# A change to a kernel

A Trainium2 kernel in raw Bass. Each change is traced through the code before it is run; then its result is given, and at the end why.

## The inputs

From the reference program:

~~~python
D_MODEL = 2048
BATCH = 1
SEQ = 256
DEPTH = 1
EPS = 1e-6
CHUNK = 128
A_GROUPS = 8
A_WIDTH = 1024
A_GROUP_DIM = A_WIDTH // A_GROUPS
B_WIDTH = 1024
SHORT_CONV = 3
ATTN_HEADS = 8
ATTN_HEAD_DIM = 128
C_WIDTH = ATTN_HEADS * ATTN_HEAD_DIM
IDX_HEADS = 16
IDX_HEAD_DIM = 64
TOPK_MAX = 256
Q_BLOCK = 128
NUM_BUCKETS = 32
MAX_DISTANCE = 128
NEG_INF = -1e30
SECTION_SIZES = (
    A_WIDTH, A_WIDTH, A_WIDTH,
    B_WIDTH, B_WIDTH, B_WIDTH, B_WIDTH,
    C_WIDTH, C_WIDTH, C_WIDTH, C_WIDTH,
    IDX_HEADS * IDX_HEAD_DIM, IDX_HEAD_DIM, IDX_HEADS,
    D_MODEL, D_MODEL, D_MODEL,
)
IN_COLS = 18512
kernel_name = "hybrid_gated_sgu_shortconv_dsa"
_drawn_inputs = setup_inputs
def setup_inputs(seed: int = 0) -> dict:
    key = jax.random.key(seed)
    ks = jax.random.split(key, 14)
    f32 = jnp.float32
    nrm = lambda k, shape, s: jax.random.normal(k, shape, f32) * s
    return {
        "x": nrm(ks[0], (BATCH, SEQ, D_MODEL), 1.0),
        "norm_g": 1.0 + nrm(ks[1], (DEPTH, D_MODEL), 0.02),
        "w_in": nrm(ks[2], (DEPTH, D_MODEL, IN_COLS), D_MODEL ** -0.5),
        "a_ws": nrm(ks[3], (DEPTH, A_GROUPS, CHUNK, CHUNK), CHUNK ** -0.5),
        "a_b": 1.0 + nrm(ks[4], (DEPTH, A_GROUPS, CHUNK), 0.1),
        "b_conv": nrm(ks[5], (DEPTH, SHORT_CONV, B_WIDTH), SHORT_CONV ** -0.5),
        "p_a": nrm(ks[6], (DEPTH, A_WIDTH, D_MODEL), A_WIDTH ** -0.5),
        "p_b": nrm(ks[7], (DEPTH, B_WIDTH, D_MODEL), B_WIDTH ** -0.5),
        "p_c": nrm(ks[8], (DEPTH, C_WIDTH, D_MODEL), C_WIDTH ** -0.5),
        "w_o": nrm(ks[9], (DEPTH, D_MODEL, D_MODEL), D_MODEL ** -0.5),
        "rel_bias": nrm(ks[10], (NUM_BUCKETS, ATTN_HEADS), 0.5),
        "final_g": 1.0 + nrm(ks[11], (D_MODEL,), 0.02),
    }
def setup_inputs(seed=0):
    import zlib
    import numpy as np
    out = dict(_drawn_inputs(seed))
    spreads = {}
    factors = {'norm_g': 3.01, 'final_g': 8.444, 'a_b': 5.079, 'rel_bias': 4.338}
    for name, (base, spread) in spreads.items():
        noise = np.random.default_rng([zlib.crc32(name.encode()), seed]).standard_normal(out[name].shape)
        drawn = base * np.exp(spread * noise) if base else spread * noise
        out[name] = __import__('jax').numpy.asarray(drawn.astype(out[name].dtype))
    for name, factor in factors.items():
        out[name] = (out[name] * factor).astype(out[name].dtype)
    return out
~~~

## The kernel

This version passes the check below. Parts that the changes do not touch are left out, as marked.

~~~python
from contextlib import ExitStack
import concourse.bass as bass
from concourse import mybir
F32 = mybir.dt.float32
F32R = mybir.dt.float32r
ACT = mybir.ActivationFunctionType
ALU = mybir.AluOpType
AX_X = mybir.AxisListType.X
P = 128
SEQ = 256
D = 2048
T = SEQ // P
KD = D // P
WIDTH = 1024
KW = WIDTH // P
HEADS = 8
IDX_HEADS = 16
IDX_DIM = 64
TOPK = 64
BUCKETS = 32
MAX_DISTANCE = 128
TAPS = 3
EPS = 1e-6
NEG = -1e30
TAKEN = -3e38
SCALE = float(P) ** -0.5
N = 512
RING = 4
KS = 2
SUB = KD // KS
SUBP = KW // KS
A_U, A_V, A_Z = 0, 1024, 2048
B_G, B_C, B_X, B_Z = 3072, 4096, 5120, 6144
C_Q, C_K, C_V, C_Z = 7168, 8192, 9216, 10240
I_Q, I_K = 11264, 12288
G_A, G_B, G_C = 12368, 14416, 16464
IKW = IDX_DIM + IDX_HEADS
# ... lines 38 to 52 left out
SUBO = SUBP0 + 4 * 3 * SUBP
SUBS = SUBO + 4 * SUB
CH1, CH2, CH3, CH4, CH5, CH6, CH7, CHP, CHO = 1, 5, 13, 15, 19, 27, 35, 37, 49
Q, K, V, BG, BX, BZ = 0, 2, 4, 6, 8, 10
EARLY = 12
CZ, IQ, BC, AZ, YB, AU, AV, GB, GC, GA = 0, 2, 2, 2, 2, 4, 6, 6, 10, 14
KEEP = 18
def trunk(nc, x, norm_g, w_in, a_ws, a_b, b_conv, p_a, p_b, p_c, w_o, rel_bias, final_g,
          identity, flip, buckets, out):
    table_dram = nc.dram_tensor("bias_table", (HEADS, N), F32).ap()
# ... lines 63 to 65 left out
    x_v = x[0].rearrange("(t p) d -> p t d", p=P)
    out_v = out[0].rearrange("(t p) d -> p t d", p=P)
    with ExitStack() as ctx:
        def sb(name, shape, dt=F32):
            return ctx.enter_context(nc.sbuf_tensor(name, shape, dt))
        def sem(name):
            return ctx.enter_context(nc.semaphore(name))
        raw = sb("raw", [P, RING, KS * N])
        wh = sb("wh", [P, RING, KS * N], F32R)
        wl = sb("wl", [P, RING, KS * N], F32R)
        hh = sb("hh", [P, KD, SEQ], F32R)
        hl = sb("hl", [P, KD, SEQ], F32R)
        guard = nc.sbuf_tensor("early", [P, T, EARLY * N], F32)
        early = guard.__enter__()
# ... lines 80 to 82 left out
        keep = sb("keep", [P, T, KEEP * N])
        ws_t = sb("ws_t", [P, KW, P])
        ident = sb("ident", [P, P])
        ik_t = sb("ik_t", [P, SEQ])
        iw = sb("iw", [P, T, IDX_HEADS])
        ab_t = sb("ab_t", [P, KW])
        conv_t = sb("conv_t", [P, TAPS, KW])
        stats = sb("stats", [P, 48])
        psum = ctx.enter_context(nc.psum_tensor("psum", [P, 8, N], F32))
        acc = [psum[:, t] for t in range(T)]
        bank = [psum[:, 2 + i] for i in range(6)]
        acc_p = [[psum[:, T * b + t] for t in range(T)] for b in range(3)]
        bank_m = [psum[:, 6 + i] for i in range(2)]
        def section(buf, slot, n=2):
            return buf[:, :, slot * N:(slot + n) * N]
        def chunk(buf, slot, t):
            return buf[:, t, bass.ds(slot * N, N)]
        def block(buf, slot, i):
            return buf[:, :, bass.ds(slot * N + i * P, P)]
        def blk(ap):
            return ap.rearrange("p (a c) -> p a c", c=P)
        x_s = section(keep, 4, 4)
        g_all = keep[:, 0, 8 * N:12 * N]
        xn = section(keep, 12, 4)
        ws_s = early[:, 0, 0:KW * P]
        small = early[:, 0, 2048:2048 + P]
        onehot = early[0:BUCKETS, 0, 2560:2560 + N]
        rel = early[0:BUCKETS, 0, 3072:3072 + HEADS]
        table = early[0:HEADS, 0, 3584:3584 + N]
        flip_s = early[:, 0, 4096:4096 + P]
        ik_s = early[:, 0, 4608:4608 + T * P]
        bias_rev = keep[:, 1, 8 * N:12 * N]
        bias = keep[:, 0, 8 * N:12 * N].rearrange("p (h s) -> p h s", h=HEADS)
        bias_m = keep[:, 0, 12 * N:18 * N].rearrange("p (h s) -> p h s", h=HEADS)
# ... lines 117 to 133 left out
        x_o = section(keep, 2, 4)
        fg_all = keep[:, 0, 10 * N:14 * N]
        y_out = section(keep, 14, 4)
        ssq = stats[:, 24:32].rearrange("p (t c) -> p t c", t=T)
        var, root, inv, tmp2 = stats[:, 32:34], stats[:, 34:36], stats[:, 36:38], stats[:, 38:40]
        x_loaded = [sem(f"x_loaded{t}") for t in range(T)]
        g_loaded = sem("g_loaded")
        small_loaded = sem("small_loaded")
        raw_loaded = [sem(f"raw_loaded{s}") for s in range(RING)]
        high_split = sem("high_split")
        low_split = sem("low_split")
        sub_used = sem("sub_used")
        tile0_done = sem("tile0_done")
        evac = [sem(f"evac{t}") for t in range(T)]
        sq_done, var_done, root_done = sem("sq_done"), sem("var_done"), sem("root_done")
        norm_step = sem("norm_step")
        xn_ready, xt_done, hh_ready, hl_ready = sem("xn_ready"), sem("xt_done"), sem("hh_ready"), sem("hl_ready")
        ikw_ready, ikt_done, ikt_ready = sem("ikw_ready"), sem("ikt_done"), sem("ikt_ready")
        small_done, small_ready, ws_masked = sem("small_done"), sem("small_ready"), sem("ws_masked")
        table_done, table_ready, table_stored = sem("table_done"), sem("table_ready"), sem("table_stored")
        bias_loaded, bias_done, bias_ready = sem("bias_loaded"), sem("bias_done"), sem("bias_ready")
# ... lines 155 to 165 left out
        mt_done, mh_ready, ml_ready = sem("mt_done"), sem("mh_ready"), sem("ml_ready")
        xo_loaded, fg_loaded, ssq_ready = sem("xo_loaded"), sem("fg_loaded"), sem("ssq_ready")
        xo_ready = [sem(f"xo_ready{t}") for t in range(T)]
        xg_ready, inv_ready, stored = sem("xg_ready"), sem("inv_ready"), sem("stored")
        y_ready = [sem(f"y_ready{t}") for t in range(T)]
        block_ = ctx.enter_context(nc.Block())
        @block_.sync
        def _(sp):
            for t in range(T):
                sp.dma_start(x_s[:, t], x_v[:, t]).then_inc(x_loaded[t], 16)
                if t == 0:
                    sp.dma_start(g_all, norm_g.to_broadcast([P, D])).then_inc(g_loaded, 16)
            for n in range(2):
                sp.dma_start(raw[:, n, 0:KW * IKW].rearrange("p (k c) -> p k c", k=KW),
                             w_in_v[:, n * KW:(n + 1) * KW, I_K:I_K + IKW]).then_inc(raw_loaded[n], 16)
            def load(n, slot, k0, weights, col):
                sp.wait_ge(low_split, n - RING + 1)
                sp.dma_start(raw[:, slot].rearrange("p (k c) -> p k c", k=KS),
                             weights[:, k0:k0 + KS, bass.ds(col, N)]).then_inc(raw_loaded[slot], 16)
            for g in range(2):
                sp.dma_start(raw[:, 2 + g].rearrange("p (k c) -> p k c", k=KS),
                             w_in_v[:, KS * g:KS * g + KS, C_Z:C_Z + N]).then_inc(raw_loaded[2 + g], 16)
            for g in range(2, SUB):
                load(SUB1 + g, (SUB1 + g) % RING, KS * g, w_in_v, C_Z)
            for g in range(SUB):
                load(SUB1 + SUB + g, (SUB1 + g) % RING, KS * g, w_in_v, C_Z + N)
            first = SUB1 + 2 * SUB
            for col, count in PHASE1[1:] + PHASE2 + PHASE3 + PHASE4 + PHASE5 + PHASE6 + PHASE7:
                with sp.Fori(0, count) as c:
                    for g in range(SUB):
                        load(first + SUB * c + g, (SUB1 + g) % RING, KS * g, w_in_v, col + N * c)
                first += SUB * count
            with sp.Fori(0, 4) as j:
                for b in range(3):
                    for g in range(SUBP):
                        n = SUBP * b + g
                        load(SUBP0 + 3 * SUBP * j + n, (SUB1 + n) % RING, KS * g, p_v[b], N * j)
            sp.wait_ge(yt_done, 8)
            sp.wait_ge(yl_ready, 12)
            sp.dma_start(x_o, x_v).then_inc(xo_loaded, 16)
            with sp.Fori(0, 4) as j:
                for g in range(SUB):
                    load(SUBO + SUB * j + g, (SUB1 + g) % RING, KS * g, w_o_v, N * j)
            sp.wait_ge(merge_ready, 4 * T)
            sp.dma_start(fg_all, final_g.unsqueeze(0).to_broadcast([P, D])).then_inc(fg_loaded, 16)
            for i in range(2 * T):
                t, half = i % T, slice((i // T) * WIDTH, (i // T + 1) * WIDTH)
                sp.wait_ge(y_ready[t], i // T + 1)
                sp.dma_start(out_v[:, t, half], y_out[:, t, half]).then_inc(stored, 16)
            sp.wait_ge(stored, 16 * 2 * T)
        @block_.gpsimd
        def _(pool):
            pool.dma_start(ident[:], identity).then_inc(small_loaded, 16)
            pool.dma_start(flip_s, flip).then_inc(small_loaded, 16)
            pool.dma_start(onehot, buckets).then_inc(small_loaded, 16)
            pool.dma_start(rel, rel_bias).then_inc(small_loaded, 16)
            pool.dma_start(small[0:KW], a_b[0]).then_inc(small_loaded, 16)
            pool.dma_start(small[KW:KW + TAPS * KW], b_conv[0].rearrange("r (k c) -> (r k) c", c=P)).then_inc(small_loaded, 16)
            pool.dma_start(ws_s.rearrange("p (g s) -> p g s", g=KW), a_ws[0].rearrange("g t s -> t g s")).then_inc(small_loaded, 16)
            pool.wait_ge(table_ready, 1)
            pool.dma_start(table_dram, table).then_inc(table_stored, 16)
            pool.wait_ge(table_stored, 16)
            pool.wait_ge(hl_ready, 2 * KD // 4)
            pool.dma_start(bias_rev.rearrange("p (h s) -> p h s", h=HEADS),
                           bass.AP(table_dram.tensor, 0, [[1, P], [N, HEADS], [1, SEQ]])).then_inc(bias_loaded, 16)
            pool.wait_ge(small_ready, 4)
            pool.affine_select(out=ws_t[:], in_=ws_t[:], compare_op=ALU.is_ge, fill=0.0, base=0,
                               pattern=[[0, KW], [1, P]], channel_multiplier=-1).then_inc(ws_masked, 1)
            pool.wait_ge(score_step, 1 + 4 * HEADS)
            for i, c in enumerate((0, SEQ)):
                pool.affine_select(out=score[:, c:c + P], in_=score[:, c:c + P], compare_op=ALU.is_ge, fill=NEG,
                                   base=0, pattern=[[-1, P]], channel_multiplier=1).then_inc(score_masked, 1)
            pool.wait_ge(mask_ready, 1)
            for c in (0, SEQ):
                pool.affine_select(out=mask[:, c:c + P], in_=mask[:, c:c + P], compare_op=ALU.is_ge, fill=NEG,
                                   base=0, pattern=[[-1, P]], channel_multiplier=1).then_inc(bias_masked, 1)
            pool.wait_ge(bias_masked, 2)
            pool.wait_ge(bias_ready, 4)
            for h in range(HEADS):
                pool.tensor_tensor(bias_m[:, h, 0:P], bias[:, h, P:SEQ], mask[:, 0:P], ALU.add).then_inc(bias_masked, 1)
                pool.tensor_tensor(bias_m[:, h, P:], bias[:, h], mask[:, P:], ALU.add).then_inc(bias_masked, 1)
            pool.wait_ge(fg_loaded, 16)
            for j in range(4):
                for t in range(T):
                    c = slice(j * N, (j + 1) * N)
                    pool.wait_ge(xo_ready[t], j + 1)
                    pool.tensor_tensor(y_out[:, t, c], x_o[:, t, c], fg_all[:, c], ALU.mult).then_inc(xg_ready, 1)
        @block_.scalar
        def _(act):
            def split(n, slot, turn, width=KS * N):
                act.wait_ge(raw_loaded[slot], 16 * (turn + 1))
                act.copy(wh[:, slot, 0:width], raw[:, slot, 0:width]).then_inc(high_split, 1)
            def split_ahead(base, it, per, g):
                act.wait_ge(sub_used, base + per * it + g + 1)
                split(0, (SUB1 + g) % RING, (base - SUB1) // RING + (per // RING) * it + (SUB1 + g) // RING + 1)
            def move(q, dst):
                act.wait_ge(tile0_done, q + 1)
                act.copy(dst, acc[0]).then_inc(evac[0], 1)
            for t in range(T):
                act.wait_ge(x_loaded[t], 16)
                act.activation(xn[:, t], x_s[:, t], ACT.Square, accum_out=ssq[:, t, 0:1]).then_inc(sq_done, 1)
                act.wait_ge(var_done, t + 1)
                act.activation(root[:, t:t + 1], var[:, t:t + 1], ACT.Sqrt).then_inc(root_done, 1)
            for n in range(2):
                split(n, n, 0, KW * IKW)
            for i in range(2 * KD // 4):
                t, k = i // 4, 4 * (i % 4)
                act.wait_ge(xt_done, i + 1)
                act.copy(hh[:, k:k + 4, t * P:(t + 1) * P], blk(bank[i % 6])).then_inc(hh_ready, 1)
            for n in range(2, 4):
                split(n, n, 0)
            act.wait_ge(sub_used, 1)
            split(4, 0, 1)
            act.wait_ge(sub_used, 2)
            act.wait_ge(tile0_done, 1)
            for i in range(2):
                act.copy(ik_s[:, i * IDX_DIM:(i + 1) * IDX_DIM], acc[0][:, 0:IDX_DIM]).then_inc(ikw_ready, 1)
            act.mul(iw[:, 0], acc[0][:, IDX_DIM:IKW], IDX_HEADS ** -0.5 * IDX_DIM ** -0.5).then_inc(evac[0], 1)
            split(5, 1, 1)
            act.wait_ge(small_done, 3)
            act.copy(ab_t[:], bank[2][:, 0:KW]).then_inc(small_ready, 1)
            act.copy(conv_t[:], bank[2][:, KW:KW + TAPS * KW].rearrange("p (r k) -> p r k", r=TAPS)).then_inc(small_ready, 1)
            for i in range(2):
                act.copy(ws_t[:, 4 * i:4 * i + 4], blk(bank[3 + i])).then_inc(small_ready, 1)
            act.wait_ge(table_done, 1)
            act.copy(table, bank[5][0:HEADS]).then_inc(table_ready, 1)
            act.wait_ge(ikt_done, 1)
            act.copy(ik_t[:], bank[0][:, 0:SEQ]).then_inc(ikt_ready, 1)
            with act.Fori(0, 4) as c:
                for g in range(SUB):
                    if g == SUB - 1:
# ... lines 297 to 299 left out
            for i in range(4):
                act.copy(keep[:, 0, (8 + i) * N:(9 + i) * N], bank[i]).then_inc(bias_ready, 1)
            with act.Fori(0, 8) as c:
                for g in range(SUB):
                    if g == 0:
                        act.copy(iq_s, block(keep, IQ, c)).then_inc(iq_ready, 1)
                    if g == 2:
                        act.wait_ge(iqt_done, c + 1)
                        act.copy(iq_t, bank[0][:, 0:SEQ]).then_inc(iqt_ready, 1)
                    if g == 4:
                        act.wait_ge(index_done, c + 1)
# ... lines 311 to 378 left out
            def high_merged(j, i):
                act.wait_ge(mt_done, 2 * j + i + 1)
                act.copy(hh[:, bass.ds(4 * j + 2 * i, 2)], bank_m[i].rearrange("p (k t) -> p k t", k=2)).then_inc(mh_ready, 1)
            def outputs(j, first):
                for n in range(3 * SUBP):
                    if n % SUBP == 0:
                        gate = (GC, GA, GB)[n // SUBP]
                        here = keep[:, :, bass.ds((gate + j) * N, N)]
                        act.activation(here, here, ACT.Sigmoid).then_inc(sig_ready, 1)
                    if n in (2, 3) and not first:
                        high_merged(j - 1, n - 2)
                    split_ahead(SUBP0, j, 3 * SUBP, n)
# ... lines 391 to 393 left out
            def squares(j):
                for t in range(T):
                    act.wait_ge(xo_ready[t], j + 1)
                    act.activation(part[:, t], x_o[:, t, bass.ds(j * N, N)], ACT.Square,
                                   accum_out=ssq[:, t, bass.ds(j, 1)]).then_inc(ssq_ready, 1)
            for g in range(SUB):
                if g in (2, 3):
# ... lines 401 to 409 left out
                    squares(2)
                split_ahead(SUBO, 3, SUB, g)
            squares(3)
            act.wait_ge(var_done, T + 1)
            act.activation(root, var, ACT.Sqrt).then_inc(root_done, 1)
            act.wait_ge(xg_ready, 4 * T)
            act.wait_ge(inv_ready, T + 1)
            for i in range(2):
                here = y_out[:, 0, i * WIDTH:(i + 1) * WIDTH]
                act.activation(here, here, ACT.Copy, scale=inv[:, 0:1]).then_inc(y_ready[0], 1)
        @block_.vector
        def _(dve):
            def split(n, slot, width=KS * N):
                dve.wait_ge(high_split, n + 1)
                dve.tensor_tensor(wl[:, slot, 0:width], raw[:, slot, 0:width], wh[:, slot, 0:width].bitcast(F32),
                                  ALU.subtract).then_inc(low_split, 1)
            def split_ahead(base, it, per, g):
                split(base + per * it + g + RING, (SUB1 + g) % RING)
            def move(q, last, dst):
                dve.wait_ge(sub_used, last + 1)
                dve.tensor_copy(dst, acc[1]).then_inc(evac[1], 1)
            steps, invs = [0], [0]
            def rsqrt(cols):
                v, r, i, s = (a[:, cols] for a in (var, root, inv, tmp2))
                for op in (lambda: dve.reciprocal(i, r),
                           lambda: dve.tensor_tensor(s, i, i, ALU.mult),
                           lambda: dve.tensor_tensor(s, s, v, ALU.mult),
                           lambda: dve.tensor_scalar(s, s, -0.5, 1.5, ALU.mult, ALU.add)):
                    op().then_inc(norm_step, 1)
                    steps[0] += 1
                    dve.wait_ge(norm_step, steps[0])
                invs[0] += 1
                dve.tensor_tensor(i, i, s, ALU.mult).then_inc(inv_ready, 1)
                dve.wait_ge(inv_ready, invs[0])
            for t in range(T):
                dve.wait_ge(sq_done, t + 1)
                dve.tensor_scalar(var[:, t:t + 1], ssq[:, t, 0:1], 1.0 / D, EPS, ALU.mult, ALU.add).then_inc(var_done, 1)
                dve.wait_ge(root_done, t + 1)
                dve.wait_ge(var_done, t + 1)
                rsqrt(slice(t, t + 1))
                if t == 0:
                    dve.wait_ge(g_loaded, 16)
                for i in range(4):
                    c = slice(i * N, (i + 1) * N)
                    dve.scalar_tensor_tensor(xn[:, t, c], x_s[:, t, c], inv[:, t:t + 1], g_all[:, c],
                                             ALU.mult, ALU.mult).then_inc(xn_ready, 1)
            for n in range(2):
                split(n, n, KW * IKW)
            for i in range(2 * KD // 4):
                t, k = i // 4, 4 * (i % 4)
                dve.wait_ge(hh_ready, i + 1)
                dve.tensor_tensor(hl[:, k:k + 4, t * P:(t + 1) * P], blk(bank[i % 6]),
                                  hh[:, k:k + 4, t * P:(t + 1) * P].bitcast(F32), ALU.subtract).then_inc(hl_ready, 1)
            for n in range(2, 4):
                split(n, n)
            split(4, 0)
            dve.wait_ge(sub_used, 2)
            for i in range(2):
                dve.tensor_copy(ik_s[:, P + i * IDX_DIM:P + (i + 1) * IDX_DIM], acc[1][:, 0:IDX_DIM]).then_inc(ikw_ready, 1)
            dve.tensor_scalar(iw[:, 1], acc[1][:, IDX_DIM:IKW], IDX_HEADS ** -0.5 * IDX_DIM ** -0.5, None,
                              ALU.mult).then_inc(evac[1], 1)
            split(5, 1)
            dve.memset(score, 0.0).then_inc(score_step, 1)
            with dve.Fori(0, 4) as c:
# ... lines 474 to 477 left out
            with dve.Fori(0, 8) as c:
                for g in range(SUB):
                    if g == 5:
                        for h in range(2):
                            dve.wait_ge(relu_ready, 2 * c + h + 1)
                            for t, s in enumerate((slice(0, P), slice(P, 384))):
                                if t == 0:
                                    dve.wait_ge(score_step, 4 * c + 2 * h + 1)
                                dve.scalar_tensor_tensor(score[:, s], relu[:, h, s], iw[:, t, bass.ds(2 * c + h, 1)],
                                                         score[:, s], ALU.mult, ALU.add).then_inc(score_step, 1)
                    if g == SUB - 1:
                        move(0, SUB2 + SUB * c + g, chunk(early, c, 1))
# ... lines 490 to 588 left out
            def low_merged(j, i):
                dve.wait_ge(mh_ready, 2 * j + i + 1)
                here = bass.ds(4 * j + 2 * i, 2)
                dve.tensor_tensor(hl[:, here], bank_m[i].rearrange("p (k t) -> p k t", k=2), hh[:, here].bitcast(F32),
                                  ALU.subtract).then_inc(ml_ready, 1)
            def outputs(j, first):
                for n in range(3 * SUBP):
                    if n in (2, 3) and not first:
                        low_merged(j - 1, n - 2)
                    if n % SUBP == SUBP - 1:
                        b = n // SUBP
                        gate = (GC, GA, GB)[b]
                        dst = merged if b == 0 else part
                        dve.wait_ge(sig_ready, 3 * j + b + 1)
                        dve.wait_ge(tile0_done, CHP + 3 * j + b + 1)
                        dve.tensor_tensor(dst[:, 0], acc_p[b][0], keep[:, 0, bass.ds((gate + j) * N, N)], ALU.mult).then_inc(evac[0], 1)
                        dve.wait_ge(sub_used, SUBP0 + 3 * SUBP * j + n + 1)
                        dve.tensor_tensor(dst[:, 1], acc_p[b][1], keep[:, 1, bass.ds((gate + j) * N, N)], ALU.mult).then_inc(evac[1], 1)
                        for t in range(T if b else 0):
                            dve.wait_ge(evac[t], CHP + 3 * j + b + 1)
                            if b == 2:
                                dve.wait_ge(merge_step, T * j + t + 1)
                            dve.tensor_tensor(merged[:, t], merged[:, t], part[:, t],
                                              ALU.add).then_inc(merge_step if b == 1 else merge_ready, 1)
                    split_ahead(SUBP0, j, 3 * SUBP, n)
            outputs(0, True)
            with dve.Fori(1, 4) as j:
                outputs(j, False)
            def residual(j, t):
                here = x_o[:, t, bass.ds(j * N, N)]
                dve.tensor_tensor(here, psum[:, bass.ds(T * j + t, 1)].rearrange("p a n -> p (a n)"), here,
                                  ALU.add).then_inc(xo_ready[t], 1)
            dve.wait_ge(xo_loaded, 16)
            for g in range(SUB):
# ... lines 623 to 625 left out
            with dve.Fori(1, 3) as j:
                for g in range(SUB):
                    if g == 0:
                        dve.wait_ge(sub_used, SUBO + SUB * j)
                        for t in range(T):
                            residual(j - 1, t)
                    split_ahead(SUBO, j, SUB, g)
            for g in range(SUB - RING):
                if g == 0:
                    dve.wait_ge(sub_used, SUBO + SUB * 3)
                    for t in range(T):
                        residual(2, t)
                split_ahead(SUBO, 3, SUB, g)
            dve.wait_ge(tile0_done, CHO + 4)
            residual(3, 0)
            dve.wait_ge(sub_used, SUBO + SUB * 4)
            residual(3, 1)
            dve.wait_ge(ssq_ready, T * 4)
            dve.reduce_sum(tmp2, ssq, AX_X).then_inc(norm_step, 1)
            steps[0] += 1
            dve.wait_ge(norm_step, steps[0])
            dve.tensor_scalar(var, tmp2, 1.0 / D, EPS, ALU.mult, ALU.add).then_inc(var_done, 1)
            dve.wait_ge(root_done, T + 1)
            dve.wait_ge(var_done, T + 1)
            rsqrt(slice(0, T))
            dve.wait_ge(xg_ready, 4 * T)
            for i in range(2):
                here = y_out[:, 1, i * WIDTH:(i + 1) * WIDTH]
                dve.tensor_scalar(here, here, inv[:, 1:2], None, ALU.mult).then_inc(y_ready[1], 1)
        @block_.tensor
        def _(pe):
            def product(n, slot, g, last, high, low, k0, q, width=N, ks=KS, free=None, dst=acc):
                pe.wait_ge(low_split, n + 1)
                w_h, w_l = (w[:, slot, 0:ks * width].rearrange("p (k c) -> p k c", k=ks) for w in (wh, wl))
                for t in range(T):
                    tok = slice(t * P, (t + 1) * P)
                    if g == 0 and free is not None:
                        pe.wait_ge(free[t], q)
                    for j in range(ks):
                        h, l = high[:, k0 + j, tok], low[:, k0 + j, tok]
                        start, stop = g == 0 and j == 0, last and j == ks - 1
                        to = dst[t][:, 0:width]
                        pe.matmul(to, h, w_h[:, j], start=start, stop=False)
                        pe.matmul(to, h, w_l[:, j], start=False, stop=False)
                        mm = pe.matmul(to, l, w_h[:, j], start=False, stop=stop)
                    if last and t == 0:
                        mm.then_inc(tile0_done, 1)
                mm.then_inc(sub_used, 1)
            def transpose(dst, src):
                return pe.transpose(dst, src, ident[:])
            pe.wait_ge(small_loaded, 16 * 7)
            for i in range(2 * KD // 4):
                t, k = i // 4, 4 * (i % 4)
                pe.wait_ge(xn_ready, i + 1)
                if i >= 6:
                    pe.wait_ge(hl_ready, i - 5)
                for j in range(4):
                    mm = transpose(bank[i % 6][:, j * P:(j + 1) * P], xn[:, t, (k + j) * P:(k + j + 1) * P])
                mm.then_inc(xt_done, 1)
            pe.wait_ge(hl_ready, 2 * KD // 4)
            for n in range(2):
                product(n, n, n, n == 1, hh, hl, n * KW, 0, width=IKW, ks=KW)
            some = KW + TAPS * KW
            pe.transpose(bank[2][:, 0:some], small[0:some], ident[0:some, 0:some]).then_inc(small_done, 1)
            for i in range(2):
                for j in range(4):
                    mm = transpose(bank[3 + i][:, j * P:(j + 1) * P], ws_s[:, (4 * i + j) * P:(4 * i + j + 1) * P])
                mm.then_inc(small_done, 1)
            pe.matmul(bank[5][0:HEADS], rel, onehot, start=True, stop=True).then_inc(table_done, 1)
            pe.wait_ge(ikw_ready, 4)
            for t in range(T):
                mm = transpose(bank[0][:, t * P:(t + 1) * P], ik_s[:, t * P:(t + 1) * P])
            mm.then_inc(ikt_done, 1)
            with pe.Fori(0, 4) as c:
                for g in range(SUB):
                    product(SUB1 + SUB * c + g, (SUB1 + g) % RING, g, g == SUB - 1, hh, hl, KS * g, CH1 + c, free=evac)
            pe.wait_ge(bias_loaded, 16)
            pe.wait_ge(ikt_ready, 1)
            for i in range(4):
                mm = pe.matmul(bank[i], flip_s, bias_rev[:, i * N:(i + 1) * N], start=True, stop=True)
            mm.then_inc(bias_done, 1)
            with pe.Fori(0, 8) as c:
                for g in range(SUB):
                    product(SUB2 + SUB * c + g, (SUB1 + g) % RING, g, g == SUB - 1, hh, hl, KS * g, CH2 + c, free=evac)
                    if g == 1:
                        pe.wait_ge(bias_ready, 4)
                        pe.wait_ge(iq_ready, c + 1)
                        for t in range(T):
                            mm = transpose(bank[0][:, t * P:(t + 1) * P], iq_s[:, t])
                        mm.then_inc(iqt_done, 1)
                    if g == 3:
                        pe.wait_ge(iqt_ready, c + 1)
                        for h in range(2):
                            half = slice(h * IDX_DIM, (h + 1) * IDX_DIM)
                            pe.matmul(bank[1 + h][:, 0:P], iq_t[half, 0:P], ik_t[half, 0:P], start=True, stop=True)
                            mm = pe.matmul(bank[1 + h][:, P:384], iq_t[half, P:SEQ], ik_t[half], start=True, stop=True)
                        mm.then_inc(index_done, 1)
            for c in range(2):
                for g in range(SUB):
# ... lines 725 to 781 left out
            def transpose_merged(j):
                pe.wait_ge(merge_ready, T * j + T)
                for i in range(2):
                    for k in range(2):
                        for t in range(T):
                            mm = transpose(bank_m[i][:, (2 * k + t) * P:(2 * k + t + 1) * P],
                                           merged[:, t, (2 * i + k) * P:(2 * i + k + 1) * P])
                    mm.then_inc(mt_done, 1)
            def outputs(j, first):
                for n in range(3 * SUBP):
                    b, g = n // SUBP, n % SUBP
                    free = evac if b == 0 or not first else None
                    product(SUBP0 + 3 * SUBP * j + n, (SUB1 + n) % RING, g, g == SUBP - 1, yh, yl,
                            b * KW + KS * g, CHP + 3 * j + b - (0 if first else 2), free=free, dst=acc_p[b])
                    if n == 1 and not first:
                        transpose_merged(j - 1)
# ... lines 798 to 801 left out
            def acc_o(j):
                return [psum[:, bass.ds(T * j + t, 1)].rearrange("p a n -> p (a n)") for t in range(T)]
# ... lines 804 to 813 left out
def yl_after(i):
    n = 2 * i + 1
    return (n + 1) // 2 + (n + 2) // 4
_INS = ['x', 'norm_g', 'w_in', 'a_ws', 'a_b', 'b_conv', 'p_a', 'p_b', 'p_c', 'w_o', 'rel_bias', 'final_g']
def _constants():
    import numpy as np
    eye = np.eye(P, dtype=np.float32)
    dist = np.maximum(SEQ - 1 - np.arange(N), 0)
    exact = BUCKETS // 2
    large = exact + (np.log(np.maximum(dist, 1) / exact) / np.log(MAX_DISTANCE / exact) * (BUCKETS - exact)).astype(np.int64)
    bucket = np.where(dist < exact, dist, np.minimum(large, BUCKETS - 1))
    onehot = (np.arange(BUCKETS)[:, None] == bucket[None]).astype(np.float32)
    return {"identity": eye, "flip": np.ascontiguousarray(eye[::-1]), "buckets": onehot}
def kernel(**inputs):
    import numpy as np
    import concourse.bacc as bacc
    from concourse.bass_utils import run_bass_kernel_spmd
    nc = bacc.Bacc("TRN2", target_bir_lowering=False, num_devices=1)
    arrays = {name: np.ascontiguousarray(inputs[name]) for name in _INS}
    arrays.update(_constants())
    args = [nc.dram_tensor(name, a.shape, F32, kind="ExternalInput").ap() for name, a in arrays.items()]
    out = nc.dram_tensor("out", (1, SEQ, D), F32, kind="ExternalOutput").ap()
    trunk(nc, *args, out)
    r = run_bass_kernel_spmd(nc, [arrays], core_ids=[0])
    return r.results[0]["out"]
~~~

## The check

Each version is built for the chip and then run in the instruction-level simulator with its race detector on. The run must end, and the outputs must be finite and agree with the reference within bounds. A version can fail by a data race, a semaphore race, a deadlock, NaN or inf, wrong values, a read of memory that it has not written, or a refusal by the build. The simulator fills memory that was never written with NaN and refuses most reads of bytes that still belong to an earlier tile.

## Change 1, to the kernel above

~~~diff
--- before.py
+++ after.py
@@ -102,15 +102,21 @@
         def blk(ap):
             return ap.rearrange("p (a c) -> p a c", c=P)
         x_s = section(keep, 4, 4)
-        g_all = keep[:, 0, 8 * N:12 * N]
-        xn = section(keep, 12, 4)
+        squared = section(keep, 0, 4)
+        xg = section(keep, 12, 4)
+        g_row = early[0:1, 1, 0:D]
+        ones = early[0:1, 1, 2048:2048 + P]
+        g_all = [psum[:, i] for i in (7, 6, 1, 0)]
+        g_s = keep[:, 0, 8 * N:12 * N]
+        diag = early[:, 1, 2560:2560 + T * P].rearrange("p (t c) -> p t c", t=T)
+        ikw_acc = psum[0:IKW, 7, 0:SEQ]
         ws_s = early[:, 0, 0:KW * P]
         small = early[:, 0, 2048:2048 + P]
         onehot = early[0:BUCKETS, 0, 2560:2560 + N]
         rel = early[0:BUCKETS, 0, 3072:3072 + HEADS]
         table = early[0:HEADS, 0, 3584:3584 + N]
         flip_s = early[:, 0, 4096:4096 + P]
-        ik_s = early[:, 0, 4608:4608 + T * P]
+        iw_s = early[IDX_DIM:IKW, 0, 4608:4608 + SEQ]
         bias_rev = keep[:, 1, 8 * N:12 * N]
         bias = keep[:, 0, 8 * N:12 * N].rearrange("p (h s) -> p h s", h=HEADS)
         bias_m = keep[:, 0, 12 * N:18 * N].rearrange("p (h s) -> p h s", h=HEADS)
@@ -136,9 +142,10 @@
         y_out = section(keep, 14, 4)
         ssq = stats[:, 24:32].rearrange("p (t c) -> p t c", t=T)
         var, root, inv, tmp2 = stats[:, 32:34], stats[:, 34:36], stats[:, 36:38], stats[:, 38:40]
-        x_loaded = [sem(f"x_loaded{t}") for t in range(T)]
+        scratch = stats[:, 40:41]
+        x_loaded = [sem(f"x_loaded{i}") for i in range(2 * T)]
         g_loaded = sem("g_loaded")
-        small_loaded = sem("small_loaded")
+        ident_loaded, small_loaded = sem("ident_loaded"), sem("small_loaded")
         raw_loaded = [sem(f"raw_loaded{s}") for s in range(RING)]
         high_split = sem("high_split")
         low_split = sem("low_split")
@@ -147,8 +154,10 @@
         evac = [sem(f"evac{t}") for t in range(T)]
         sq_done, var_done, root_done = sem("sq_done"), sem("var_done"), sem("root_done")
         norm_step = sem("norm_step")
-        xn_ready, xt_done, hh_ready, hl_ready = sem("xn_ready"), sem("xt_done"), sem("hh_ready"), sem("hl_ready")
-        ikw_ready, ikt_done, ikt_ready = sem("ikw_ready"), sem("ikt_done"), sem("ikt_ready")
+        const_ready, g_ready, g_copied, diag_ready = sem("const_ready"), sem("g_ready"), sem("g_copied"), sem("diag_ready")
+        xt_done, hh_ready, hl_ready = sem("xt_done"), sem("hh_ready"), sem("hl_ready")
+        xg_ready = [sem(f"xg_ready{t}") for t in range(T)]
+        iws_ready, iwt_done, iw_ready = sem("iws_ready"), sem("iwt_done"), sem("iw_ready")
         small_done, small_ready, ws_masked = sem("small_done"), sem("small_ready"), sem("ws_masked")
         table_done, table_ready, table_stored = sem("table_done"), sem("table_ready"), sem("table_stored")
         bias_loaded, bias_done, bias_ready = sem("bias_loaded"), sem("bias_done"), sem("bias_ready")
@@ -166,15 +175,14 @@
         mt_done, mh_ready, ml_ready = sem("mt_done"), sem("mh_ready"), sem("ml_ready")
         xo_loaded, fg_loaded, ssq_ready = sem("xo_loaded"), sem("fg_loaded"), sem("ssq_ready")
         xo_ready = [sem(f"xo_ready{t}") for t in range(T)]
-        xg_ready, inv_ready, stored = sem("xg_ready"), sem("inv_ready"), sem("stored")
+        xf_ready, inv_ready, stored = sem("xf_ready"), sem("inv_ready"), sem("stored")
         y_ready = [sem(f"y_ready{t}") for t in range(T)]
         block_ = ctx.enter_context(nc.Block())
         @block_.sync
         def _(sp):
-            for t in range(T):
-                sp.dma_start(x_s[:, t], x_v[:, t]).then_inc(x_loaded[t], 16)
-                if t == 0:
-                    sp.dma_start(g_all, norm_g.to_broadcast([P, D])).then_inc(g_loaded, 16)
+            for i in range(2 * T):
+                t, half = i // 2, slice((i % 2) * WIDTH, (i % 2 + 1) * WIDTH)
+                sp.dma_start(x_s[:, t, half], x_v[:, t, half]).then_inc(x_loaded[i], 16)
             for n in range(2):
                 sp.dma_start(raw[:, n, 0:KW * IKW].rearrange("p (k c) -> p k c", k=KW),
                              w_in_v[:, n * KW:(n + 1) * KW, I_K:I_K + IKW]).then_inc(raw_loaded[n], 16)
@@ -215,17 +223,21 @@
             sp.wait_ge(stored, 16 * 2 * T)
         @block_.gpsimd
         def _(pool):
-            pool.dma_start(ident[:], identity).then_inc(small_loaded, 16)
-            pool.dma_start(flip_s, flip).then_inc(small_loaded, 16)
-            pool.dma_start(onehot, buckets).then_inc(small_loaded, 16)
             pool.dma_start(rel, rel_bias).then_inc(small_loaded, 16)
             pool.dma_start(small[0:KW], a_b[0]).then_inc(small_loaded, 16)
             pool.dma_start(small[KW:KW + TAPS * KW], b_conv[0].rearrange("r (k c) -> (r k) c", c=P)).then_inc(small_loaded, 16)
+            pool.dma_start(onehot, buckets).then_inc(small_loaded, 16)
+            pool.dma_start(flip_s, flip).then_inc(small_loaded, 16)
             pool.dma_start(ws_s.rearrange("p (g s) -> p g s", g=KW), a_ws[0].rearrange("g t s -> t g s")).then_inc(small_loaded, 16)
+            for i in range(4):
+                c = slice(i * N, (i + 1) * N)
+                if i % 2 == 0:
+                    pool.wait_ge(x_loaded[2 + i // 2], 16)
+                pool.wait_ge(g_copied, i + 1)
+                pool.tensor_tensor(xg[:, 1, c], x_s[:, 1, c], g_s[:, c], ALU.mult).then_inc(xg_ready[1], 1)
             pool.wait_ge(table_ready, 1)
             pool.dma_start(table_dram, table).then_inc(table_stored, 16)
             pool.wait_ge(table_stored, 16)
-            pool.wait_ge(hl_ready, 2 * KD // 4)
             pool.dma_start(bias_rev.rearrange("p (h s) -> p h s", h=HEADS),
                            bass.AP(table_dram.tensor, 0, [[1, P], [N, HEADS], [1, SEQ]])).then_inc(bias_loaded, 16)
             pool.wait_ge(small_ready, 4)
@@ -249,7 +261,7 @@
                 for t in range(T):
                     c = slice(j * N, (j + 1) * N)
                     pool.wait_ge(xo_ready[t], j + 1)
-                    pool.tensor_tensor(y_out[:, t, c], x_o[:, t, c], fg_all[:, c], ALU.mult).then_inc(xg_ready, 1)
+                    pool.tensor_tensor(y_out[:, t, c], x_o[:, t, c], fg_all[:, c], ALU.mult).then_inc(xf_ready, 1)
         @block_.scalar
         def _(act):
             def split(n, slot, turn, width=KS * N):
@@ -259,38 +271,48 @@
                 act.wait_ge(sub_used, base + per * it + g + 1)
                 split(0, (SUB1 + g) % RING, (base - SUB1) // RING + (per // RING) * it + (SUB1 + g) // RING + 1)
             def move(q, dst):
-                act.wait_ge(tile0_done, q + 1)
+                act.wait_ge(tile0_done, q)
                 act.copy(dst, acc[0]).then_inc(evac[0], 1)
+            act.dma_start(g_row, norm_g).then_inc(g_loaded, 16)
+            act.dma_start(ident[:], identity).then_inc(ident_loaded, 16)
+            act.wait_ge(const_ready, 2)
+            act.activation(scratch, tmp2[:, 0:1], ACT.Sqrt)
             for t in range(T):
-                act.wait_ge(x_loaded[t], 16)
-                act.activation(xn[:, t], x_s[:, t], ACT.Square, accum_out=ssq[:, t, 0:1]).then_inc(sq_done, 1)
-                act.wait_ge(var_done, t + 1)
+                for i in range(2):
+                    if t == 0:
+                        for c in range(2 * i, 2 * i + 2):
+                            act.wait_ge(g_ready, c + 1)
+                            act.copy(g_s[:, c * N:(c + 1) * N], g_all[c]).then_inc(g_copied, 1)
+                    act.wait_ge(x_loaded[2 * t + i], 16)
+                    half = slice(i * WIDTH, (i + 1) * WIDTH)
+                    act.activation(squared[:, t, half], x_s[:, t, half], ACT.Square,
+                                   accum_out=ssq[:, t, i:i + 1]).then_inc(sq_done, 1)
+                act.wait_ge(var_done, 2 * t + 2)
                 act.activation(root[:, t:t + 1], var[:, t:t + 1], ACT.Sqrt).then_inc(root_done, 1)
-            for n in range(2):
-                split(n, n, 0, KW * IKW)
             for i in range(2 * KD // 4):
                 t, k = i // 4, 4 * (i % 4)
+                if i == 4:
+                    for n in range(2):
+                        split(n, n, 0, KW * IKW)
                 act.wait_ge(xt_done, i + 1)
-                act.copy(hh[:, k:k + 4, t * P:(t + 1) * P], blk(bank[i % 6])).then_inc(hh_ready, 1)
+                act.copy(hh[:, k:k + 4, t * P:(t + 1) * P], blk(bank[i % 4])).then_inc(hh_ready, 1)
             for n in range(2, 4):
                 split(n, n, 0)
             act.wait_ge(sub_used, 1)
             split(4, 0, 1)
             act.wait_ge(sub_used, 2)
-            act.wait_ge(tile0_done, 1)
-            for i in range(2):
-                act.copy(ik_s[:, i * IDX_DIM:(i + 1) * IDX_DIM], acc[0][:, 0:IDX_DIM]).then_inc(ikw_ready, 1)
-            act.mul(iw[:, 0], acc[0][:, IDX_DIM:IKW], IDX_HEADS ** -0.5 * IDX_DIM ** -0.5).then_inc(evac[0], 1)
+            act.mul(iw_s, ikw_acc[IDX_DIM:IKW], IDX_HEADS ** -0.5 * IDX_DIM ** -0.5).then_inc(iws_ready, 1)
+            act.copy(ik_t[0:IDX_DIM], ikw_acc[0:IDX_DIM]).then_inc(evac[0], 1)
             split(5, 1, 1)
             act.wait_ge(small_done, 3)
-            act.copy(ab_t[:], bank[2][:, 0:KW]).then_inc(small_ready, 1)
-            act.copy(conv_t[:], bank[2][:, KW:KW + TAPS * KW].rearrange("p (r k) -> p r k", r=TAPS)).then_inc(small_ready, 1)
+            act.copy(ab_t[:], bank[1][:, 0:KW]).then_inc(small_ready, 1)
+            act.copy(conv_t[:], bank[1][:, KW:KW + TAPS * KW].rearrange("p (r k) -> p r k", r=TAPS)).then_inc(small_ready, 1)
             for i in range(2):
-                act.copy(ws_t[:, 4 * i:4 * i + 4], blk(bank[3 + i])).then_inc(small_ready, 1)
+                act.copy(ws_t[:, 4 * i:4 * i + 4], blk(bank[2 + i])).then_inc(small_ready, 1)
             act.wait_ge(table_done, 1)
-            act.copy(table, bank[5][0:HEADS]).then_inc(table_ready, 1)
-            act.wait_ge(ikt_done, 1)
-            act.copy(ik_t[:], bank[0][:, 0:SEQ]).then_inc(ikt_ready, 1)
+            act.copy(table, bank[4][0:HEADS]).then_inc(table_ready, 1)
+            act.wait_ge(iwt_done, 1)
+            act.copy(iw[:], bank[0][:, 0:T * IDX_HEADS].rearrange("p (t h) -> p t h", t=T)).then_inc(iw_ready, 1)
             with act.Fori(0, 4) as c:
                 for g in range(SUB):
                     if g == SUB - 1:
@@ -410,9 +432,9 @@
                     squares(2)
                 split_ahead(SUBO, 3, SUB, g)
             squares(3)
-            act.wait_ge(var_done, T + 1)
+            act.wait_ge(var_done, 2 * T + 1)
             act.activation(root, var, ACT.Sqrt).then_inc(root_done, 1)
-            act.wait_ge(xg_ready, 4 * T)
+            act.wait_ge(xf_ready, 4 * T)
             act.wait_ge(inv_ready, T + 1)
             for i in range(2):
                 here = y_out[:, 0, i * WIDTH:(i + 1) * WIDTH]
@@ -441,33 +463,48 @@
                 invs[0] += 1
                 dve.tensor_tensor(i, i, s, ALU.mult).then_inc(inv_ready, 1)
                 dve.wait_ge(inv_ready, invs[0])
-            for t in range(T):
-                dve.wait_ge(sq_done, t + 1)
-                dve.tensor_scalar(var[:, t:t + 1], ssq[:, t, 0:1], 1.0 / D, EPS, ALU.mult, ALU.add).then_inc(var_done, 1)
+            dve.memset(tmp2, 1.0).then_inc(const_ready, 1)
+            dve.memset(ones, 1.0).then_inc(const_ready, 1)
+            def variance(t):
+                dve.wait_ge(sq_done, 2 * t + 1)
+                dve.tensor_scalar(tmp2[:, t:t + 1], ssq[:, t, 0:1], 1.0 / D, EPS, ALU.mult, ALU.add).then_inc(var_done, 1)
+                dve.wait_ge(sq_done, 2 * t + 2)
+                dve.wait_ge(var_done, 2 * t + 1)
+                dve.scalar_tensor_tensor(var[:, t:t + 1], ssq[:, t, 1:2], 1.0 / D, tmp2[:, t:t + 1],
+                                         ALU.mult, ALU.add).then_inc(var_done, 1)
+            def diagonal(t):
                 dve.wait_ge(root_done, t + 1)
-                dve.wait_ge(var_done, t + 1)
+                dve.wait_ge(var_done, 2 * t + 2)
                 rsqrt(slice(t, t + 1))
                 if t == 0:
-                    dve.wait_ge(g_loaded, 16)
-                for i in range(4):
-                    c = slice(i * N, (i + 1) * N)
-                    dve.scalar_tensor_tensor(xn[:, t, c], x_s[:, t, c], inv[:, t:t + 1], g_all[:, c],
-                                             ALU.mult, ALU.mult).then_inc(xn_ready, 1)
-            for n in range(2):
-                split(n, n, KW * IKW)
+                    dve.wait_ge(ident_loaded, 16)
+                dve.tensor_scalar(diag[:, t], ident[:], inv[:, t:t + 1], None, ALU.mult).then_inc(diag_ready, 1)
+            dve.wait_ge(const_ready, 2)
+            for i in range(4):
+                c = slice(i * N, (i + 1) * N)
+                if i % 2 == 0:
+                    dve.wait_ge(x_loaded[i // 2], 16)
+                dve.wait_ge(g_copied, i + 1)
+                dve.tensor_tensor(xg[:, 0, c], x_s[:, 0, c], g_s[:, c], ALU.mult).then_inc(xg_ready[0], 1)
+                if i == 1:
+                    variance(0)
+                if i == 2:
+                    diagonal(0)
+            variance(1)
+            diagonal(1)
             for i in range(2 * KD // 4):
                 t, k = i // 4, 4 * (i % 4)
+                if i == 4:
+                    for n in range(2):
+                        split(n, n, KW * IKW)
                 dve.wait_ge(hh_ready, i + 1)
-                dve.tensor_tensor(hl[:, k:k + 4, t * P:(t + 1) * P], blk(bank[i % 6]),
+                dve.tensor_tensor(hl[:, k:k + 4, t * P:(t + 1) * P], blk(bank[i % 4]),
                                   hh[:, k:k + 4, t * P:(t + 1) * P].bitcast(F32), ALU.subtract).then_inc(hl_ready, 1)
             for n in range(2, 4):
                 split(n, n)
             split(4, 0)
             dve.wait_ge(sub_used, 2)
-            for i in range(2):
-                dve.tensor_copy(ik_s[:, P + i * IDX_DIM:P + (i + 1) * IDX_DIM], acc[1][:, 0:IDX_DIM]).then_inc(ikw_ready, 1)
-            dve.tensor_scalar(iw[:, 1], acc[1][:, IDX_DIM:IKW], IDX_HEADS ** -0.5 * IDX_DIM ** -0.5, None,
-                              ALU.mult).then_inc(evac[1], 1)
+            dve.tensor_copy(ik_t[IDX_DIM:P], ikw_acc[0:IDX_DIM]).then_inc(evac[1], 1)
             split(5, 1)
             dve.memset(score, 0.0).then_inc(score_step, 1)
             with dve.Fori(0, 4) as c:
@@ -600,7 +637,7 @@
                         gate = (GC, GA, GB)[b]
                         dst = merged if b == 0 else part
                         dve.wait_ge(sig_ready, 3 * j + b + 1)
-                        dve.wait_ge(tile0_done, CHP + 3 * j + b + 1)
+                        dve.wait_ge(tile0_done, CHP + 3 * j + b)
                         dve.tensor_tensor(dst[:, 0], acc_p[b][0], keep[:, 0, bass.ds((gate + j) * N, N)], ALU.mult).then_inc(evac[0], 1)
                         dve.wait_ge(sub_used, SUBP0 + 3 * SUBP * j + n + 1)
                         dve.tensor_tensor(dst[:, 1], acc_p[b][1], keep[:, 1, bass.ds((gate + j) * N, N)], ALU.mult).then_inc(evac[1], 1)
@@ -636,7 +673,7 @@
                     for t in range(T):
                         residual(2, t)
                 split_ahead(SUBO, 3, SUB, g)
-            dve.wait_ge(tile0_done, CHO + 4)
+            dve.wait_ge(tile0_done, CHO + 3)
             residual(3, 0)
             dve.wait_ge(sub_used, SUBO + SUB * 4)
             residual(3, 1)
@@ -646,9 +683,9 @@
             dve.wait_ge(norm_step, steps[0])
             dve.tensor_scalar(var, tmp2, 1.0 / D, EPS, ALU.mult, ALU.add).then_inc(var_done, 1)
             dve.wait_ge(root_done, T + 1)
-            dve.wait_ge(var_done, T + 1)
+            dve.wait_ge(var_done, 2 * T + 1)
             rsqrt(slice(0, T))
-            dve.wait_ge(xg_ready, 4 * T)
+            dve.wait_ge(xf_ready, 4 * T)
             for i in range(2):
                 here = y_out[:, 1, i * WIDTH:(i + 1) * WIDTH]
                 dve.tensor_scalar(here, here, inv[:, 1:2], None, ALU.mult).then_inc(y_ready[1], 1)
@@ -673,34 +710,52 @@
                 mm.then_inc(sub_used, 1)
             def transpose(dst, src):
                 return pe.transpose(dst, src, ident[:])
-            pe.wait_ge(small_loaded, 16 * 7)
+            pe.wait_ge(const_ready, 2)
+            pe.wait_ge(g_loaded, 16)
+            for i in range(4):
+                pe.matmul(g_all[i], ones, g_row[:, i * N:(i + 1) * N], start=True, stop=True).then_inc(g_ready, 1)
             for i in range(2 * KD // 4):
                 t, k = i // 4, 4 * (i % 4)
-                pe.wait_ge(xn_ready, i + 1)
-                if i >= 6:
-                    pe.wait_ge(hl_ready, i - 5)
+                if k == 0:
+                    pe.wait_ge(diag_ready, t + 1)
+                pe.wait_ge(xg_ready[t], i % 4 + 1)
+                if t == 1:
+                    pe.wait_ge(hl_ready, i - 3)
                 for j in range(4):
-                    mm = transpose(bank[i % 6][:, j * P:(j + 1) * P], xn[:, t, (k + j) * P:(k + j + 1) * P])
+                    mm = pe.matmul(bank[i % 4][:, j * P:(j + 1) * P], xg[:, t, (k + j) * P:(k + j + 1) * P], diag[:, t],
+                                   start=True, stop=True)
                 mm.then_inc(xt_done, 1)
-            pe.wait_ge(hl_ready, 2 * KD // 4)
-            for n in range(2):
-                product(n, n, n, n == 1, hh, hl, n * KW, 0, width=IKW, ks=KW)
+            for k in range(KD):
+                n, i = k // KW, k % KW
+                if i == 0:
+                    pe.wait_ge(low_split, n + 1)
+                if k % 4 == 0:
+                    pe.wait_ge(hl_ready, KD // 4 + k // 4 + 1)
+                w_h, w_l = (w[:, n, i * IKW:(i + 1) * IKW] for w in (wh, wl))
+                pe.matmul(ikw_acc, w_h, hh[:, k], start=k == 0, stop=False)
+                pe.matmul(ikw_acc, w_l, hh[:, k], start=False, stop=False)
+                mm = pe.matmul(ikw_acc, w_h, hl[:, k], start=False, stop=k == KD - 1)
+                if k == KW - 1:
+                    mm.then_inc(sub_used, 1)
+            mm.then_inc(sub_used, 1)
             some = KW + TAPS * KW
-            pe.transpose(bank[2][:, 0:some], small[0:some], ident[0:some, 0:some]).then_inc(small_done, 1)
+            pe.wait_ge(small_loaded, 16 * 6)
+            pe.transpose(bank[1][:, 0:some], small[0:some], ident[0:some, 0:some]).then_inc(small_done, 1)
             for i in range(2):
                 for j in range(4):
-                    mm = transpose(bank[3 + i][:, j * P:(j + 1) * P], ws_s[:, (4 * i + j) * P:(4 * i + j + 1) * P])
+                    mm = transpose(bank[2 + i][:, j * P:(j + 1) * P], ws_s[:, (4 * i + j) * P:(4 * i + j + 1) * P])
                 mm.then_inc(small_done, 1)
-            pe.matmul(bank[5][0:HEADS], rel, onehot, start=True, stop=True).then_inc(table_done, 1)
-            pe.wait_ge(ikw_ready, 4)
+            pe.matmul(bank[4][0:HEADS], rel, onehot, start=True, stop=True).then_inc(table_done, 1)
+            pe.wait_ge(iws_ready, 1)
             for t in range(T):
-                mm = transpose(bank[0][:, t * P:(t + 1) * P], ik_s[:, t * P:(t + 1) * P])
-            mm.then_inc(ikt_done, 1)
+                mm = pe.transpose(bank[0][:, t * IDX_HEADS:(t + 1) * IDX_HEADS], iw_s[:, t * P:(t + 1) * P],
+                                  ident[IDX_DIM:IKW, IDX_DIM:IKW])
+            mm.then_inc(iwt_done, 1)
             with pe.Fori(0, 4) as c:
                 for g in range(SUB):
                     product(SUB1 + SUB * c + g, (SUB1 + g) % RING, g, g == SUB - 1, hh, hl, KS * g, CH1 + c, free=evac)
             pe.wait_ge(bias_loaded, 16)
-            pe.wait_ge(ikt_ready, 1)
+            pe.wait_ge(iw_ready, 1)
             for i in range(4):
                 mm = pe.matmul(bank[i], flip_s, bias_rev[:, i * N:(i + 1) * N], start=True, stop=True)
             mm.then_inc(bias_done, 1)
~~~

### Trace

1. The hunks in order.
- Layout: adds `squared` (keep slots 0-3), `xg` (keep 12-15), `g_row`, `ones` and `diag` (early t=1, columns 0:2048, 2048:2176, 2560:2816), `g_all` in PSUM 7, 6, 1, 0, `g_s` (keep t=0, slots 8-11), `ikw_acc` (PSUM 7, partitions 0:80), and `iw_s` (early t=0, partitions 64:80, columns 4608:4864).
- Stats and semaphores: `scratch` is column 40. `x_loaded` has four entries, `ident_loaded` is split off, new norm semaphores appear, and the final `xg_ready` becomes `xf_ready`.
- sync: x is loaded in four halves, with no broadcast of g.
- gpsimd: six small loads, the t=1 gain products, and the `hl_ready` wait removed.
- scalar: two DMAs, a dummy Sqrt, g copies, halved squares, banks mod 4, `iw_s`, half of `ik_t`, and `tile0_done` thresholds one lower.
- vector: memsets, t=0 gain products, two-part variance, `diag`, and the other half of `ik_t`.
- tensor: gain broadcast, matmul by `diag`, transposed index-key product, and `iw` transposes.

2. Gain broadcast. PE waits `const_ready` 2 and `g_loaded` 16. It then runs `pe.matmul(g_all[i], ones, g_row[...])` with K=1, M=128, N=512, one bank each. ACT waits `g_ready` c+1 and copies into `g_s`. Both operands start at partition 0 and have writers before the read. The values equal the old broadcast.

3. Does the start-up order cycle?
- DVE at i=0 needs `x_loaded[0]` and `g_copied` 1. ACT at t=0, i=0 copies c=0,1, so `g_copied` reaches 2 before the square.
- DVE at i=1 runs `variance(0)`, needing `sq_done` 1 and 2. ACT reaches 2 after copies 2,3 and `x_loaded[1]`, with no DVE dependency beyond the opening memsets.
- ACT waits `var_done` 2, supplied by `variance(0)`. Then `root_done` 1 releases `diagonal(0)` at DVE i=2.
- For t=1, `sq_done` 3,4 come before `var_done` 4, then `root_done` 2.
- Pool waits only on loads and `g_copied`. No cycle exists.

4. Is `tmp2` reused safely? The dummy Sqrt reads `tmp2[:, 0:1]` with no increment. DVE overwrites it only after `sq_done` 1, from a later ACT instruction on a strict FIFO queue. Within `variance`, the second op waits `var_done` 2t+1 before using the first's output. `rsqrt` overwrites `tmp2` only after `var_done` 2t+2. The tail produces the fifth `var_done`, matching `2 * T + 1`. Columns `ssq[..., 2:4]` are not read in this part.

5. Transposing with scale. `out[m,n] = sum_k xg[k,m] * diag[k,n]` gives `xg[n,m] * inv[n]`, the wanted transpose. PE waits `diag_ready` t+1 and `xg_ready[t]` i%4+1. `ident` is read by DVE after `ident_loaded`, and PE inherits that through `diag_ready`. At i=4 bank[0] is rewritten after `hl_ready` 1; at i=7 bank[3] after 4. DVE's `hl_ready` follows `hh_ready`, so both readers are covered.

6. Splits at i==4. ACT does splits 0 and 1, then hh block 4; DVE follows the same order. Of `hl_ready`, PE block 4 needs only 1, so neither side starves. SP's load 4 waits `low_split` 1, which now comes later but still comes.

7. Index-key product.
- At k=0 PE waits `low_split` 1 and `hl_ready` 5; at k=4, 6; at k=8, `low_split` 2 and 7; at k=12, 8. `hh[:, k]` covers both token tiles, and block 4+k//4 is the last writer, so the counts fit.
- Output is 80 x 256 fp32, 1 KiB in bank 7, one start and one stop.
- PSUM 7 previously held `g_all[0]`; ACT read it before `g_copied`, and PE inherits this through `xg_ready`.
- `sub_used` rises at k=7 and k=15, the same two increments. `wh[:, 0]` is rewritten after `sub_used` 1, after its eight K tiles.

8. Readers of `ikw_acc`. After `sub_used` 2, ACT does `act.mul(iw_s, ikw_acc[IDX_DIM:IKW], ...)`, then `act.copy(ik_t[0:IDX_DIM], ikw_acc[0:IDX_DIM])`. DVE does `dve.tensor_copy(ik_t[IDX_DIM:P], ikw_acc[0:IDX_DIM])`. Is anything ordering the last two? Nothing printed does. Both read bank 7, quadrants 0 and 1. The Trainium skill's PSUM page says that even read against read from two engines on one bank and quadrant raises a collision on the chip. The ACT mul works on quadrant 2 first, so DVE has a head start of one short instruction, but overlap remains possible. As memory accesses these are two reads with no write, so data order is sound. This stays open as a hardware hazard; whether the detector reports read pairs is not shown.

9. PE's neighbours at that time write banks 1, 2, 3 and 4 of `bank` (PSUM 3-6), plus bank[0] (PSUM 2). None is PSUM 7. Their previous readers ended by `hl_ready` 8. The table moved from bank[5] to bank[4], which avoids the live accumulator.

10. `iw` path. `iw_s` is written at partitions 64:80 and transposed with `ident[64:80, 64:80]`, a 16 x 16 identity at the same partitions. Outputs are [128,16] at columns 0 and 16, matching `iw[:]` as t,h. ACT copies after `iwt_done`. PE waits `iw_ready` before rewriting bank[0]. `iqt`/`relu` work follows on ACT, so DVE's use of `iw` after `relu_ready` would inherit the order; the relu lines are left out.

11. `ik_t` reads. The ACT half precedes `iw_ready`. The DVE half increments `evac[1]`, and the first PHASE1 product waits `evac[1]` 1. Both halves hold the same 64 rows, as the old duplicated columns did. The partition move 0:64 to 64:128 uses supported starts.

12. `tile0_done`. The old index product gave increment number 1; it is gone. Chunk q=1 now gives count 1, matching `act.wait_ge(tile0_done, q)`. Chunk 37 gives 37, matching `CHP + 3 * j + b`; the last chunk, 49+3=52, matches `CHO + 3`. Direct waits in left-out lines cannot be checked.

13. Removed Pool wait. `bias_rev` is keep t=1, slots 8-11; `g_s` is t=0 and `xg` starts at slot 12. No new tensor shares those bytes. The six `small_loaded` increments match 96, waited before `small`, `ws_s`, `rel`, `onehot` and later `flip_s`.

14. `squared` covers keep slots 0-3, where PHASE1 output lands. DVE and PE order pass through `sq_done` and `diag_ready`, before any move. `diag` and `g_row` in early t=1 are overwritten by Q, K and V moves only after PE products that follow them in order.

15. Weighing. Counts, banks and overlays close. The riskiest new access is the pair of unordered reads of `ikw_acc[0:IDX_DIM]`. Their writer is closed by both engines' `wait_ge(sub_used, 2)`, leaving a read-read bank overlap as the chief doubt. The forecast is a pass, with a bank conflict as the main alternative.

Verdict before the run: it passes the check (chance of passing: 72 in 100).

### Result

The version failed with a data race.

~~~text
PsumBankConflict: PSUM bank conflict (core 0): Activation READ(psum) and the earlier DVE READ(psum) both use PSUM bank 7, partitions 0-31, and nothing orders them: the earlier instruction is DVE instruction #36 and engine Activation is only synchronized with DVE instructions through #32.
Prior Instruction I-2192 : DVE TensorCopy wait:S[sub_used]>=2 out=[dt.float32@ik_t_set+16384:[[256, 64], [1, 256]]] in=[dt.float32@psum_set+3584:[[4096, 64], [1, 256]]]  update:S[evac1]++1
Current Instruction I-1199 : ACT TensorCopy out=[dt.float32@ik_t_set:[[256, 64], [1, 256]]] in=[dt.float32@psum_set+3584:[[4096, 64], [1, 256]]]  update:S[evac0]++1
~~~

## Trying a fix

Step 8 found it: ACT's I-1199 and DVE's I-2192 are its two reads of `ikw_acc[0:IDX_DIM]`, psum bank 7; the message flags partitions 0-31. Activation knows DVE only through #32; the read is #36. DVE must wait for `evac[0]`, which ACT's copy already increments.

~~~diff
--- before.py
+++ after.py
@@ -505,4 +505,5 @@
             split(4, 0)
             dve.wait_ge(sub_used, 2)
+            dve.wait_ge(evac[0], 1)
             dve.tensor_copy(ik_t[IDX_DIM:P], ikw_acc[0:IDX_DIM]).then_inc(evac[1], 1)
             split(5, 1)
~~~

ACT's copy is the first increment of `evac[0]`, so the wait puts both ACT reads of bank 7 before DVE's. ACT needs only `sub_used` 2 and earlier DVE work, so no cycle forms. The next `evac[0]` increment is a later ACT instruction, after the counted one, so the semaphore should not race. The main risk is a later fault in left-out lines, such as a `tile0_done` threshold. Chance of passing: 85 in 100.

The patched version passed the check.

The run confirms the order, though not on a chip. The patch cures the fault: both reads stay and no longer overlap. It also puts DVE's read after `act.mul`, which reads another quadrant. Making ACT wait for `evac[1]` before its `ik_t` copy would serve as well. That the next `evac[0]` increment comes from ACT rests on left-out lines, so it was only likely.

## Why change 1 failed

The deciding rule is that two engines may not access one PSUM bank and 32-partition quadrant unordered, two reads included; the Trainium skill's page "PSUM — Partial Sum Buffer" states it. Before the change `dve.wait_ge(sub_used, 2)` sufficed, because ACT read `acc[0]` and DVE read `acc[1]`, in different banks.

On a chip. That page reports ScalarE and VectorE reads colliding on 20 of 20 executes when their streams overlapped, with mostly wrong data. Whether these two short copies overlap on a given run on a chip has not been measured.

The trace in hindsight. Step 8 asked the right question, "Is anything ordering the last two?", and cited the rule on reads. It left the hazard open, but set against it "As memory accesses these are two reads with no write, so data order is sound", which does not answer a rule about banks. Its "head start of one short instruction" is timing and orders nothing.

Its remark "whether the detector reports read pairs is not shown" was true before the run: the check's list names a data race and does not say whether a PSUM bank conflict counts as one. The result shows that it does. The cited rule makes no exception for reads, so an unordered pair that breaks it should have weighed more against a pass.

In step 15, "Counts, banks and overlays close" is false of bank 7. The step offers `wait_ge(sub_used, 2)` as closing the writer, which says nothing about the two readers, and forecasts a pass with no line that orders them.

To carry over. When a change brings accesses of two engines to one PSUM bank and quadrant, check every pair of accesses from different engines there for a semaphore order between them, reads against reads included; a shared wait on the producer gives none.
